# A change to a kernel

A Trainium2 kernel in raw Bass. Each change is traced through the code before it is run; then its result is given, and at the end why.

## The inputs

From the reference program:

~~~python
D_MODEL = 1024
BATCH = 1
SEQ = 512
DEPTH = 2
GLA_HEADS = 4
GLA_DK = 64
GLA_DV = 128
GLA_GATE_RANK = 16
GLA_GATE_TEMP = 16.0
GLA_CHUNK = 64
NSA_HEADS = 8
NSA_KV_GROUPS = 2
NSA_HPG = NSA_HEADS // NSA_KV_GROUPS
NSA_DH = 64
NSA_CMP_BLOCK = 32
NSA_CMP_STRIDE = 16
NSA_CMP_HIDDEN = 128
NSA_SEL_BLOCK = 64
NSA_TOPN = 16
NSA_WINDOW = 512
NSA_QBLOCK = 128
NSA_BRANCHES = 3
SGU_WIDTH = 2 * D_MODEL
SGU_GROUPS = 8
SGU_CHUNK = 128
FFN_HIDDEN = 4 * D_MODEL
NORM_EPS = 1e-6
NEG_BIG = -1e30
POS_BIG = 1e30
EVEN_PROJ_SIZES = (GLA_HEADS * GLA_DK, GLA_HEADS * GLA_DK, GLA_HEADS * GLA_DV, GLA_GATE_RANK, GLA_HEADS * GLA_DV, NSA_HEADS * NSA_DH, NSA_KV_GROUPS * NSA_DH, NSA_KV_GROUPS * NSA_DH, NSA_KV_GROUPS * NSA_DH, NSA_KV_GROUPS * NSA_DH, NSA_KV_GROUPS * NSA_DH, NSA_KV_GROUPS * NSA_DH, NSA_HEADS * NSA_BRANCHES)
EVEN_PROJ_WIDTH = sum(EVEN_PROJ_SIZES)
EVEN_MIX_WIDTH = GLA_HEADS * GLA_DV + NSA_HEADS * NSA_DH
DEPTH_2 = 1
HEAD_DIM = 64
N_HEADS_B = 4
def setup_inputs(seed=0):
    out = dict(first_inputs(seed))
    for name, value in second_inputs(seed + 1).items():
        if name != "x":
            out[name + "_2"] = value
    return out
def setup_inputs(seed=0):
    import zlib
    import numpy as np
    out = dict(_drawn_inputs(seed))
    spreads = {}
    factors = {'nsa_gate_b': 4.701,
     'o_ln_g': 3.8,
     'o_ln_b': 8.0,
     'b_ada_2': 6.216,
     'norm_mix_2': 8.0,
     'norm_ffn_2': 8.0,
     'norm_final_2': 2.781}
    for name, (base, spread) in spreads.items():
        noise = np.random.default_rng([zlib.crc32(name.encode()), seed]).standard_normal(out[name].shape)
        drawn = base * np.exp(spread * noise) if base else spread * noise
        out[name] = jnp.asarray(drawn.astype(out[name].dtype))
    for name, factor in factors.items():
        out[name] = (out[name] * factor).astype(out[name].dtype)
    return out
~~~

## The kernel

This version passes the check below. Parts that the changes do not touch are left out, as marked.

~~~python
from contextlib import ExitStack
import numpy as np
import concourse.bass as bass
from concourse import mybir
F32 = mybir.dt.float32
F32R = mybir.dt.float32r
I32 = mybir.dt.int32
ALU = mybir.AluOpType
ACT = mybir.ActivationFunctionType
AX = mybir.AxisListType
P = 128
SEQ, D = 512, 1024
NT = SEQ // P
DK = D // P
EPS = 1e-6
NEG = -1e30
TILE = 2048
HD = 64
# ... lines 19 to 23 left out
CMP_N, CMP_STRIDE, CMP_BLOCK = 31, 16, 32
# ... lines 25 to 33 left out
        self.engine, self.semaphore, self.n = engine, semaphore, 0
    def link(self, instruction):
        instruction.then_inc(self.semaphore, 1)
        self.n = self.n + 1
        self.engine.wait_ge(self.semaphore, self.n)
    def enter(self, it, links):
        self.base, self.links = self.n, links
# ... lines 41 to 45 left out
        self.first, self.count, self.unit, self.done, self.per = first, count, unit, done, per
E_IN = ("small", "gq", "gk", "gv0", "kc", "gv1", "nq0", "nq1", "ks_kw", "vs_vw", "gr0", "gr1")
# ... lines 48 to 58 left out
    for name, count, units in order:
# ... lines 60 to 64 left out
def program(nc, A, out):
    S, N_TILES, N_UNITS = plan()
    TWO_PIECES = tuple(E_IN.index(name) for name in ("small", "ks_kw", "vs_vw"))
    ctx = ExitStack()
    def loaded(n):
        return 16 * (n // 2 + 1) + 16 * sum(t <= n and t % 2 == n % 2 for t in TWO_PIECES)
# ... lines 71 to 81 left out
    with ctx:
# ... lines 83 to 95 left out
        w_raw = sb("w_raw", [P, 2, TILE])
        w_hi = sb("w_hi", [P, 2, TILE], F32R)
        w_lo = sb("w_lo", [P, 2, TILE], F32R)
# ... lines 99 to 101 left out
        ident = sb("ident", [P, P])
        ones = sb("ones", [P, P])
        causal = sb("causal", [P, P])
        cols = sb("cols", [P, 174])
        col_bias = sb("col_bias", [P, 2, DK])
        col_mod = sb("col_mod", [P, 4, DK])
        small = sb("small", [P, 64])
        ss = sb("ss", [P, 16])
        rstd = sb("rstd", [P, 16])
        root = sb("root", [P, 17])
# ... lines 112 to 115 left out
        col_gain = cols[:, 0:48].rearrange("p (g k) -> p g k", g=6)
# ... lines 117 to 127 left out
        W_, M_, R_, E_, X_, Y_ = 0, 4, 20, 24, 34, 66
        work = place("work", [P, 2, SEQ], W_)
        const_rows = place("const_rows", [P, 3, P], W_)
        m = place("m", [P, NT, D], M_)
        row_gain = place("row_gain", [P, D], R_)
        x_hi = place("x_hi", [P, DK, SEQ], X_, F32R)
        x_lo = place("x_lo", [P, DK, SEQ], X_ + 16, F32R)
# ... lines 135 to 216 left out
        ps = ctx.enter_context(nc.psum_tensor("ps", [P, 8, 512], F32))
        ps_flat = ps[:, :, :].rearrange("p b c -> p (b c)")
        def sem(name):
            return ctx.enter_context(nc.semaphore(name))
        w_loaded = [sem("w_loaded_even"), sem("w_loaded_odd")]
        w_hi_ready, w_lo_ready = sem("w_hi_ready"), sem("w_lo_ready")
        mm_done, bank_free = sem("mm_done"), sem("bank_free")
        acc_free, h2_ready = sem("acc_free"), sem("h2_ready")
        x_loaded, consts_loaded, gains_loaded = [sem(f"x_loaded{t}") for t in range(NT)], sem("consts_loaded"), sem("gains_loaded")
        consts_turned, consts_taken, mod_rows_loaded = sem("consts_turned"), sem("consts_taken"), sem("mod_rows_loaded")
        e_loaded, rows_loaded = sem("e_loaded"), sem("rows_loaded")
        ws_loaded, bs_loaded = sem("ws_loaded"), sem("bs_loaded")
        x_squares = sem("x_squares")
        squares, xs_ready = sem("squares"), sem("xs_ready")
        xt_done, x_hi_ready, x_ready = sem("xt_done"), sem("x_hi_ready"), sem("x_ready")
# ... lines 232 to 259 left out
        ada_rows, ada_spread, ada_mod, c_ready = sem("ada_rows"), sem("ada_spread"), sem("ada_mod"), sem("c_ready")
        ws_summed = sem("ws_summed")
        h_ready, gate_used, y_value, y_hi_ready, cmp_loaded, cmp_x_ready, cmp_back = (sem(x) for x in (
# ... lines 263 to 269 stand in the diff
        w_e, w_eo = rows(A["e_w_in"][0]), rows(A["e_w_out"][0])
        w_f1, w_f2 = [rows(A["ffn_w1"][l]) for l in range(2)], [rows(A["ffn_w2"][l]) for l in range(2)]
        w_o, w_oo = rows(A["o_w_in"][0]), rows(A["o_w_out"][0])
# ... lines 273 to 275 left out
        def by8(t, s):
            return t[:, s, :].rearrange("p (k c) -> p k c", k=8)
# ... lines 278 to 285 left out
        def h2_base(name):
            base = {"f0_0": 0, "f0_1": 12, "f0_2": 24, "f1_0": 32, "f1_1": 44, "f1_2": 56, "g_0": 64, "g_1": 76}
            return base[name]
        HALVED = ("e_out", "f0_down2", "o_out", "f1_down2", "s_out", "g_down1")
        def sum_done(pass_no, t):
            st = S[PASSES[pass_no]]
            if PASSES[pass_no] in HALVED:
                return st.done + st.count - 2 + ((1, 2, 3, 5) if pass_no == 10 else (1, 2, 4, 5))[t]
# ... lines 294 to 300 stand in the diff
            return ps[:, bank_, c:c + 256]
        mixed_after = {6: (0, 1), 7: (2, 3), 8: (4,), 9: (5, 6), 10: (7, 8), 11: (9,), 12: (10, 11), 13: (12, 13),
# ... lines 303 to 307 left out
        ada_column = {0: 0, 1: 1, 3: 2, 4: 3}
        N_UNITS_E = [(it, t, half) for it in range(4) for t in (3, 1, 2, 0) for half in range(2)]
# ... lines 310 to 316 stand in the diff
        lo_parts = {4: (11, 0), 5: (11, 1), 13: (12, 0), 14: (12, 1)}
        def r_during(u):
# ... lines 319 to 367 left out
        def _(sp):
            def load(n, slot, pieces):
                if not isinstance(n, int) or n >= 2:
                    sp.wait_ge(w_lo_ready, n - 1)
                for dst, src in pieces:
                    sp.dma_start(dst, src).then_inc(w_loaded[slot], 16)
# ... lines 374 to 383 left out
            def load_rows(name, w, first_chunk):
                st = S[name]
                def body(i, q, it):
                    s = (st.first + q) % 2
                    load(i + st.first, s, [(by2(w_raw, s), w[:, bass.ds(i * 2 + first_chunk, 2), :])])
                tiles(sp, st, body)
            def load_pairs(name, w, first_block):
                st = S[name]
                with sp.Fori(0, st.count // 2) as it:
                    for q, col in ((0, first_block * P), (1, DFF + first_block * P)):
                        s = (st.first + q) % 2
# ... lines 395 to 402 stand in the diff
                two = {"ks_kw": (KS, KW), "vs_vw": (VS, VW)}
                name, s = E_IN[i], i % 2
                if name == "small":
                    load(i, s, [(by8(w_raw, s)[:, :, P:208], w_e[:, :, GLR + RANK - 80:GLR + RANK]),
                                (by8(w_raw, s)[:, :, 208:256], w_e[:, :, NG + NG_COLS - 48:NG + NG_COLS])])
                elif name in two:
                    load(i, s, [(by8(w_raw, s)[:, :, q * P:(q + 1) * P], w_e[:, :, c:c + P])
# ... lines 410 to 418 stand in the diff
            row_load(24, 1, 48, A["b_ada_2"][0].rearrange("(k p) -> k p", p=P))
            row_load(72, 1, 16, A["o_ln_g"][0].rearrange("(k p) -> k p", p=P))
            row_load(0, 2, 16, A["o_ln_b"][0].rearrange("(k p) -> k p", p=P))
# ... lines 422 to 428 stand in the diff
                             A["nsa_cmp_w1"][0, x].rearrange("(a q) h -> q a h", q=P)).then_inc(cmp_loaded, 16)
            for i in range(4, len(E_IN)):
                load_e(i)
            for i, chunk in enumerate(E_OUT):
                n = S["e_out"].first + i
                load(n, n % 2, [(by2(w_raw, n % 2), w_eo[:, 2 * chunk:2 * chunk + 2, :])])
            sp.wait_ge(n_taken, N_N // 2)
            row(A["norm_g"][0, 1])
            load_cols("f0_up0", w_f1[0], 0)
            def mlp_loads(l, rows_before, h_before, src):
                load_rows(f"f{l}_down0", w_f2[l], 0)
                sp.wait_ge(h_ready, h_before)
# ... lines 441 to 450 left out
            sp.wait_ge(h_ready, 8)
# ... lines 452 to 455 left out
            sp.wait_ge(y_ready, 16)
# ... lines 457 to 474 left out
            for t in range(3):
                sp.wait_ge(final_done, t + 1)
                sp.dma_start(out[0, t * P:(t + 1) * P, :], m[:, t, :]).then_inc(stored, 16)
            sp.wait_ge(last_second, 1)
            sp.dma_start(out[0, 3 * P:4 * P, D // 2:D], m[:, 3, D // 2:D]).then_inc(stored, 16)
            sp.wait_ge(stored, 16 * 5)
        @block.gpsimd
        def _(pool):
            chain = Chain(pool, pool_chain)
            nc.gpsimd.memset(ident[:, :], 0.0).then_inc(pool_chain, 1)
# ... lines 485 to 491 left out
            chain.link(nc.gpsimd.affine_select(out=ident[:, :], in_=ident[:, :], compare_op=ALU.not_equal, fill=1.0,
                                               base=0, pattern=[[-1, P]], channel_multiplier=1))
            chain.link(nc.gpsimd.affine_select(out=causal[:, :], in_=causal[:, :], compare_op=ALU.is_ge, fill=NEG,
                                               base=0, pattern=[[-1, P]], channel_multiplier=1))
            nc.gpsimd.memset(small[:, 22:23], EPS)
            nc.gpsimd.memset(ones[:, :], 1.0).then_inc(consts_made, 1)
            chain.link(nc.gpsimd.affine_select(out=gla_mask[:, :], in_=gla_mask[:, :], compare_op=ALU.is_ge, fill=0.0,
                                               base=0, pattern=[[1, P]], channel_multiplier=-1))
            chain.link(nc.gpsimd.affine_select(out=gla_mask[:, CH:P], in_=gla_mask[:, CH:P], compare_op=ALU.is_ge,
                                               fill=0.0, base=-CH, pattern=[[0, CH]], channel_multiplier=1))
            nc.gpsimd.memset(am[:, :, :, :], 0.0)
            nc.gpsimd.memset(cmp_hid[:, :, :], 0.0)
            nc.gpsimd.memset(small[:, 21:22], 4.0 * EPS)
# ... lines 505 to 510 stand in the diff
                                            base=P * t - (CMP_BLOCK - 1), pattern=[[-CMP_STRIDE, 32]],
                                            channel_multiplier=1)
# ... lines 513 to 571 left out
            nc.gpsimd.iota(col_no[:, 0:256], pattern=[[1, 256]], base=0, channel_multiplier=0).then_inc(f_made, 1)
            nc.gpsimd.iota(col_no[:, 256:257], pattern=[[0, 1]], base=0, channel_multiplier=1).then_inc(f_made, 1)
# ... lines 574 to 578 left out
        def _(act):
            chain = Chain(act, act_chain)
            def split_hi(n, slot, arrived, used):
                act.wait_ge(w_loaded[slot], arrived)
                if not isinstance(used, int) or used > 0:
                    act.wait_ge(mm_done, used)
                nc.scalar.activation(w_hi[:, slot, :], w_raw[:, slot, :], ACT.Copy).then_inc(w_hi_ready, 1)
# ... lines 586 to 609 left out
            def square_m(t, e, src, dst):
                c = e % 16
                return nc.scalar.activation(dst, src, ACT.Square, scale=1.0 / 32.0, accum_out=ss[:, c:c + 1])
            def root_of(t, e, src, dst):
                c = e % 16
                chain.link(square_m(t, e, src, dst))
                nc.scalar.activation(root[:, c:c + 1], ss[:, c:c + 1], ACT.Sqrt, bias=small[:, 22:23]).then_inc(squares, 1)
            def root_table():
# ... lines 618 to 627 stand in the diff
                    act.wait_ge(xt_done, x_base(p, a) + (3, 4, 3, 4, 7, 8, 7, 8)[k])
                    if k in (2, 3, 6, 7) or (k >= 2 and p >= 4):
                        act.wait_ge(x_ready, x_base(p, a) + k - 1)
                    if p >= 4 and k % 2:
                        nc.scalar.activation(dst, src, ACT.Identity, scale=gain,
                                             bias=col_bias[:, p - 4, k:k + 1]).then_inc(x_hi_ready, 1)
                    elif p >= 4:
                        value = work[:, k // 2 % 2, 0:256]
                        chain.link(nc.scalar.activation(value, src, ACT.Identity, scale=gain, bias=col_bias[:, p - 4, k:k + 1]))
                        nc.scalar.activation(dst, value, ACT.Copy).then_inc(x_hi_ready, 1)
                    else:
                        nc.scalar.activation(dst, src, ACT.Copy, scale=gain).then_inc(x_hi_ready, 1)
# ... lines 640 to 643 left out
            def post(pass_no, e, partial, h_before, p):
# ... lines 645 to 657 left out
                def head_split_hi(i):
                    act.wait_ge(w_loaded[(n + i) % 2], loaded(n + i))
                    nc.scalar.activation(head_hi[p, i][:, :], w_raw[:, (n + i) % 2, :], ACT.Copy).then_inc(w_hi_ready, 1)
# ... lines 661 to 676 left out
                if p < 5:
                    split_hi(n + 2, n % 2, loaded(n + 2), st.done + st.count + 1)
# ... lines 679 to 682 left out
            def cload(dst, src, s=consts_loaded):
                act.dma_start(dst, src, allow_slow_non_contiguous=True).then_inc(s, 16)
            cload(const_rows[0:32, 0, :], A["norm_g"].rearrange("l (f two) (k p) -> two (l f) k p", two=2, p=P)[0], gains_loaded)
            act.wait_ge(consts_made, 1)
            root_table()
# ... lines 688 to 708 stand in the diff
            N_E = 3
            cload(b_forget[:, :], A["b_forget_2"][0].rearrange("(k o) -> k o", o=1), mod_rows_loaded)
            def take_in(x):
                i, f = e_unit(x)
                name, bank_ = E_IN[i], x % 3
                src = ps[:, bank_, :]
                act.wait_ge(mm_done, x + 1)
                if name == "small" and f == 0:
                    o = nc.scalar.activation(f_row[HD:P, :], src[HD:P, :], ACT.Copy)
                elif name == "small":
# ... lines 719 to 732 left out
                elif name in ("nq0", "nq1"):
                    for z in range(2):
                        r = slice(z * HD, (z + 1) * HD)
                        nc.scalar.activation(nq_s[r, 4 * (name == "nq1") + 2 * f + z, :], ps[r, bank_, :], ACT.Copy,
                                             scale=HD ** -0.5).then_inc(heads_hi, 1)
                    return
                elif name == "ks_kw":
                    if f == 0:
                        act.wait_ge(gla_mm, 2)
                    for g in range(2):
                        r, other = slice(g * HD, (g + 1) * HD), slice((1 - g) * HD, (2 - g) * HD)
                        nc.scalar.activation(key_hi[f][g][r, :], ps[r, bank_, :], ACT.Copy).then_inc(heads_hi, 1)
                        nc.scalar.activation(key_hi[f][g][other, :], ps[r, bank_, :], ACT.Copy).then_inc(heads_hi, 1)
# ... lines 746 to 752 left out
            def gate_logs():
                act.wait_ge(consts_taken, 3)
# ... lines 755 to 759 left out
                for b_ in range(2):
                    nc.scalar.activation(t1[:, b_, :], t1[:, b_, :], ACT.Ln, bias=1.0).then_inc(gla_pre, 1)
# ... lines 762 to 793 left out
            def ahead_of(x):
# ... lines 795 to 798 left out
                if x == 18:
                    act.wait_ge(gn_mm, 1)
                    nc.scalar.activation(gn_sum[:, :], ps[:, 4, :], ACT.Sqrt, scale=4.0 / P,
                                         bias=small[:, 21:22]).then_inc(gn_ms, 1)
# ... lines 803 to 862 left out
            def n_exp(u, z):
# ... lines 864 to 868 left out
                nc.scalar.activation(n_prob[:, u % 2, z, 0:nk], ps[:, 2 * (u % 2) + z, 0:nk], ACT.Exp, scale=-1.0,
                                     bias=n_stat(u)[:, z:z + 1], accum_out=n_stat(u)[:, 2 + z:3 + z]).then_inc(n_exped, 1)
# ... lines 871 to 1048 left out
            def take_filled(j):
# ... lines 1050 to 1059 left out
                elif name == "s_qkb":
                    nc.scalar.activation(q_kb[:, 2 * i + f, :], src, ACT.Copy,
                                         scale=HD ** -0.5 if i == 0 else 1.0).then_inc(bank_free, 1)
# ... lines 1063 to 1110 left out
            for part in range(2):
                st, base, up_base = S[f"g_up{part}"], h2_base(f"g_{part}"), 12 * part
                def turn(i, q, it, st=st, base=base, up_base=up_base, ahead=False):
                    if not ahead:
                        split_next(st, i, q, it)
                    for f in range(2):
                        if q == 0:
                            unit_wait(st, i, f)
                            act.wait_ge(h2_ready, it * 2 + (base + f + 1))
# ... lines 1120 to 1141 left out
            nc.scalar.activation(m[:, 2, :], m[:, 2, :], ACT.Copy, scale=rstd[:, 10:11]).then_inc(final_done, 1)
            first, second = slice(0, D // 2), slice(D // 2, D)
# ... lines 1144 to 1148 left out
            nc.scalar.activation(root[:, 11:12], ss[:, 12:13], ACT.Sqrt, bias=ss[:, 11:12]).then_inc(squares, 1)
            act.wait_ge(tail_gained, 2)
            act.wait_ge(tail_rstd, 2)
            nc.scalar.activation(m[:, 3, first], m[:, 3, first], ACT.Copy, scale=rstd[:, 11:12]).then_inc(last_first, 1)
# ... lines 1153 to 1155 left out
        def _(dve):
            chain = Chain(dve, dve_chain)
            def split_lo(n, slot):
                dve.wait_ge(w_hi_ready, n + 1)
                nc.vector.tensor_tensor(w_lo[:, slot, :], w_raw[:, slot, :], w_hi[:, slot, :].bitcast(F32),
                                        ALU.subtract).then_inc(w_lo_ready, 1)
# ... lines 1162 to 1171 left out
            def rooted(e):
                c = e % 16
                dve.wait_ge(squares, e + 1)
                chain.link(nc.vector.reciprocal(rstd[:, c:c + 1], root[:, c:c + 1]))
            def normed(t, e):
# ... lines 1177 to 1187 stand in the diff
                    dve.wait_ge(x_hi_ready, x_base(p, a) + k + 1)
                    if p >= 4 and k % 2:
                        rest = work[:, k // 2 % 2, 256:512]
                        chain.link(nc.vector.scalar_tensor_tensor(rest, turned_piece(p, a, k), col_gain[:, p, k:k + 1],
                                                                  hi.bitcast(F32), ALU.mult, ALU.subtract))
                        o = nc.vector.tensor_scalar(dst, rest, col_bias[:, p - 4, k:k + 1], None, ALU.add)
                    elif p >= 4:
                        o = nc.vector.tensor_tensor(dst, work[:, k // 2 % 2, 0:256], hi.bitcast(F32), ALU.subtract)
# ... lines 1196 to 1198 left out
                    o.then_inc(x_ready, 1)
            def head_split_lo(p, i):
                n = S[HEADS[p]].first + i
                dve.wait_ge(w_hi_ready, n + 1)
                nc.vector.tensor_tensor(head_lo[p, i][:, :], w_raw[:, n % 2, :], head_hi[p, i][:, :].bitcast(F32),
                                        ALU.subtract).then_inc(w_lo_ready, 1)
            def split_counted(n):
                dve.wait_ge(w_lo_ready, n)
                split_lo(n, n % 2)
# ... lines 1208 to 1211 left out
            def post(pass_no, e, partial, row_no, p):
                n = S[HEADS[p]].first
                dve.wait_ge(rows_loaded, 16 * row_no)
                def gained(t):
                    dve.wait_ge(squares, e + 2 * (t // 2) + t + 1)
# ... lines 1217 to 1239 left out
                normed(2, e + 6)
                normed(3, e + 7)
                turned_lo(p, 1)
                dve.wait_ge(w_lo_ready, n + 2)
                split_lo(n + 2, n % 2)
            def add_sum(pass_no, t):
                dve.wait_ge(mm_done, sum_done(pass_no, t))
# ... lines 1247 to 1274 stand in the diff
                    dve.wait_ge(gla_pre, b_ + 1)
                    chain.link(nc.vector.tensor_scalar(cum[:, b_, :], cum[:, b_, :], 0.0, None, ALU.min))
                    chain.link(nc.vector.tensor_tensor(cum[:, b_, :], cum[:, b_, :], t1[:, b_, :], ALU.subtract))
# ... lines 1278 to 1281 left out
                    nc.vector.tensor_tensor(k_end[:, b_, :].rearrange("p (n c) -> p n c", c=CH),
                                            c3[:, :, CH - 1:CH].broadcast_to([P, 8, CH]), c3,
                                            ALU.subtract).then_inc(gla_log, 1)
# ... lines 1285 to 1316 left out
            def cmp_max(w):
# ... lines 1318 to 1327 left out
                nc.vector.tensor_tensor(flat, flat, stat.unsqueeze(2).broadcast_to([P, 16, 32]),
                                        ALU.subtract).then_inc(cmp_less, 1)
# ... lines 1330 to 1349 left out
            def heads_low(x):
                bank_ = x % 3
# ... lines 1352 to 1358 left out
            def keys_low(x):
                bank_, f = x % 3, x - 16
                for g in range(2):
                    r, other = slice(g * HD, (g + 1) * HD), slice((1 - g) * HD, (2 - g) * HD)
                    dve.wait_ge(heads_hi, 8 + 4 * f + 2 * g + 2)
                    for dst in (r, other):
                        o = nc.vector.tensor_tensor(key_lo[f][g][dst, :], ps[r, bank_, :],
                                                    key_hi[f][g][r, :].bitcast(F32), ALU.subtract)
                o.then_inc(bank_free, 1)
# ... lines 1368 to 1376 stand in the diff
                if x == 5:
                    nc.vector.memset(state[:, :, 0, :], 0.0)
# ... lines 1379 to 1399 left out
                if x == 17:
# ... lines 1401 to 1403 left out
                    nc.vector.reciprocal(gn_sum[:, :], gn_sum[:, :]).then_inc(gn_rs, 1)
# ... lines 1405 to 1435 left out
            def n_take(pair):
                it, t, half = N_UNITS_E[2 * pair]
                toks = slice(t * P, (t + 1) * P)
# ... lines 1439 to 1441 left out
                nc.vector.tensor_tensor(lo, src, hi.bitcast(F32), ALU.subtract).then_inc(n_taken, 1)
# ... lines 1443 to 1449 left out
            def gla_part(hd):
                dve.wait_ge(gla_hi_ready, hd + 1)
                nc.vector.tensor_tensor(gla_lo[:, hd, :], o_gla[:, hd, :], gla_hi[:, hd, :].bitcast(F32),
                                        ALU.subtract).then_inc(gla_ready, 1)
            def split_lo_part(n, part):
                dve.wait_ge(w_hi_ready, n + 1)
                c = slice(part * TILE // 2, (part + 1) * TILE // 2)
                o = nc.vector.tensor_tensor(w_lo[:, n % 2, c], w_raw[:, n % 2, c], w_hi[:, n % 2, c].bitcast(F32), ALU.subtract)
                if part:
                    o.then_inc(w_lo_ready, 1)
# ... lines 1460 to 1489 left out
            def mlp_up(l, part):
                st = S[f"f{l}_up{part}"]
                columns = ada_taken_at.get((l, part), {})
                for i in range(st.count):
                    if part or i > 1:
                        split_next(st, i, i)
                    for f in range(2):
# ... lines 1497 to 1499 left out
                        blk = slice(i * 2 + f, i * 2 + f + 1)
# ... lines 1501 to 1748 left out
            def mg_part(f):
                dve.wait_ge(y_hi_ready, 16 + f + 1)
                nc.vector.tensor_tensor(mg_lo[:, f, :], gate_of(f), mg_hi[:, f, :].bitcast(F32),
                                        ALU.subtract).then_inc(mg_ready, 1)
# ... lines 1753 to 1775 left out
            def swiglu_pair(st, part, it, ahead):
                for q in range(2):
# ... lines 1778 to 1781 left out
                    for f in range(2):
                        blk, w_ = bass.ds(it * 2 + f, 1), work[:, f:f + 1, :]
# ... lines 1784 to 1788 left out
                        two_parts(h2_hi[:, blk, :], h2_lo[:, blk, :], w_).then_inc(h2_ready, 1)
# ... lines 1790 to 1810 left out
            def ended(t, cols, done):
# ... lines 1812 to 1814 left out
                nc.vector.tensor_tensor(h[:, t, cols], h[:, t, cols], m[:, t, cols], ALU.add).then_inc(h_ready, 1)
# ... lines 1816 to 1828 left out
            def rooted_for_act(e):
                c = e % 16
                dve.wait_ge(squares, e + 1)
                nc.vector.reciprocal(rstd[:, c:c + 1], root[:, c:c + 1]).then_inc(tail_rstd, 1)
# ... lines 1833 to 1841 left out
            nc.vector.tensor_scalar(m[:, 3, halves[1]], m[:, 3, halves[1]], rstd[:, 11:12], None,
                                    ALU.mult).then_inc(last_second, 1)
        @block.tensor
        def _(pe):
            def mm3(dst, a_hi, a_lo, b_hi, b_lo, start, stop_):
                nc.tensor.matmul(dst, a_hi, b_hi, start=start, stop=False)
                nc.tensor.matmul(dst, a_hi, b_lo, start=False, stop=False)
# ... lines 1849 to 1867 stand in the diff
                    c = (t % 2) * P
                    o = nc.tensor.transpose(turned_piece(p, t // 2, k)[:, c:c + P], m[:, t, k * P:(k + 1) * P], ident[:, :])
                    if t % 2:
                        o.then_inc(xt_done, 1)
            def head_tile(p, st, i, a, first, between=None):
                n, toks, base = st.first + i, slice(256 * a, 256 * a + 256), x_base(p, a)
                hi, lo = head_by8(head_hi, p, i), head_by8(head_lo, p, i)
                pe.wait_ge(w_hi_ready, n + 1)
                if first:
                    if a == 0:
                        pe.wait_ge(bank_free, st.unit + 2 * i + 2)
                    pe.wait_ge(w_lo_ready, n + 1)
                    begun = 0 if a else 3
                    for k, f in ([(k, f) for f in range(2) for k in range(begun)] +
                                 [(k, f) for k in range(begun, DK) for f in range(2)]):
                        pe.wait_ge(x_ready, base + max(k + 1, begun + f if begun else 1))
# ... lines 1884 to 1889 left out
                for f in range(2):
                    dst, blk = ps[:, (st.unit + 2 * i + f) % 4, toks], slice(f * P, (f + 1) * P)
# ... lines 1892 to 1898 left out
                pe.wait_ge(w_lo_ready, n + 1)
                for f in range(2):
                    dst, blk = ps[:, (st.unit + 2 * i + f) % 4, toks], slice(f * P, (f + 1) * P)
# ... lines 1902 to 1905 left out
            def turned_tile(st, i, source=None, q=None, after=None):
                s = (st.first + (i if q is None else q)) % 2
                pe.wait_ge(w_lo_ready, i + (st.first + 1))
                hi, lo = by8(w_hi, s), by8(w_lo, s)
                for f in range(2):
                    b_ = (st.unit + 2 * (i if q is None else q) + f) % 4
                    pe.wait_ge(bank_free, i * 2 + (st.unit + f + 1))
                    blk = slice(f * P, (f + 1) * P)
                    for k in range(DK):
                        if source is not None and f == 0:
                            pe.wait_ge(x_ready, DK * source + k + 1)
# ... lines 1917 to 1928 left out
            def straight_tile(st, i, q):
                s = (st.first + q) % 2
                pe.wait_ge(w_lo_ready, i + (st.first + 1))
                hi, lo = by8(w_hi, s), by8(w_lo, s)
                for t in range(NT):
# ... lines 1934 to 1936 left out
                    for k in range(DK):
                        toks = slice(t * P, (t + 1) * P)
# ... lines 1939 to 1942 left out
            def wide_tile(st, i):
                s, (j, part) = (st.first + i) % 2, divmod(i, 2)
                pe.wait_ge(w_lo_ready, st.first + i + 1)
                hi, lo = by4(w_hi, s), by4(w_lo, s)
                for t in range(NT):
                    toks = slice(t * P, (t + 1) * P)
# ... lines 1949 to 1992 left out
            def summed(name, pass_no, a_hi, a_lo, ready=None, base=0, by_token=False, before=None, order=(2, 3, 0, 1)):
                st = S[name]
                def part(i, t):
                    pe.wait_ge(w_lo_ready, st.first + i + 1)
                    last = pass_no == 10 and (i, t) == (st.count - 1, NT - 1)
                    if ready is not None:
                        pe.wait_ge(ready, i * 2 + (base + 2))
                    s, toks = (st.first + i) % 2, slice(t * P, (t + 1) * P)
                    hi, lo = by2(w_hi, s), by2(w_lo, s)
                    for half in range(2):
                        for kk in range(2):
                            k, cols = i * 2 + kk, slice(half * 512, half * 512 + 512)
# ... lines 2005 to 2026 left out
            pe.wait_ge(consts_made, 1)
            warm(8)
# ... lines 2029 to 2036 stand in the diff
                    nc.tensor.transpose(ps[:, 2 + which, 0:count], const_rows[0:count, which, :],
                                        ident[0:count, 0:count]).then_inc(consts_turned, 1)
# ... lines 2039 to 2047 stand in the diff
                if name == "small" and f == 1:
                    pe.wait_ge(bank_free, 4 + 1)
                    for t in range(NT):
                        o = nc.tensor.transpose(ps[:, bank_, t * 32:(t + 1) * 32], f_row[96:128, t * P:(t + 1) * P],
                                                ident[96:128, 96:128])
                elif name in ("gv0", "gv1", "vs_vw"):
                    for t in (2 * f, 2 * f + 1):
                        for k in range(DK):
                            toks = slice(t * P, (t + 1) * P)
                            o = mm3(ps[:, bank_, (t % 2) * 256:(t % 2) * 256 + 256], x_hi[:, k, toks], x_lo[:, k, toks],
                                    hi[:, k, :], lo[:, k, :], k == 0, k == DK - 1)
# ... lines 2059 to 2083 stand in the diff
                for b_ in range(2):
                    nc.tensor.matmul(ps[:, 6 + b_, :], w_gate[HD:HD + RANK, b_ * P:(b_ + 1) * P], f_row[HD:HD + RANK, :],
                                     start=True, stop=True).then_inc(gla_mm, 1)
# ... lines 2087 to 2099 left out
            def cmp_turn_back():
                pe.wait_ge(cmp_act, 1)
                n = HD + 2 * CMP_N
                nc.tensor.transpose(ps[:, 7, 320:320 + n], cmp_rows[0:n, :], ident[0:n, 0:n]).then_inc(cmp_back, 1)
# ... lines 2104 to 2137 left out
            def scores_gla(v):
                b_, t = divmod(v, 4)
                toks = slice(t * P, (t + 1) * P)
# ... lines 2141 to 2146 left out
            def turn_gla(v):
                b_, t = divmod(v, 4)
                toks = slice(t * P, (t + 1) * P)
                nc.tensor.transpose(ps[:, 3, P:2 * P], k_end[:, b_, toks], ident[:, :]).then_inc(gla_a, 1)
# ... lines 2151 to 2188 left out
            def gn_spreads():
                pe.wait_ge(gn_rs, 1)
                for hd in range(GLA_HEADS):
                    r = slice(32 * hd, 32 * hd + 32)
                    nc.tensor.matmul(ps[:, 3 + hd, :], ident[r, 32 * hd:32 * hd + 1].broadcast_to([32, P]), gn_sum[r, :],
                                     start=True, stop=True).then_inc(gn_spread, 1)
            def in_the_middle(x):
                if x == 15:
# ... lines 2197 to 2204 stand in the diff
                    gate_scores()
                if 8 <= x < 16:
                    ds_gla(x - 8)
# ... lines 2208 to 2229 left out
            def n_scores(u):
                it, t, half = N_UNITS_E[u]
                hd, g, nk, toks = 2 * it + half, it // 2, P * (t + 1), slice(t * P, (t + 1) * P)
# ... lines 2233 to 2268 left out
            def fill_r(x, k):
                i, f = divmod(x, 2)
                if k == 0:
                    pe.wait_ge(w_lo_ready, i + 1)
# ... lines 2273 to 2275 left out
                hi, lo, blk = by8(w_hi, i % 2), by8(w_lo, i % 2), slice(f * P, (f + 1) * P)
# ... lines 2277 to 2285 left out
            def e_part(i, t):
                st = S["e_out"]
                pe.wait_ge(w_lo_ready, st.first + i + 1)
                s, toks = (st.first + i) % 2, slice(t * P, (t + 1) * P)
                hi, lo = by2(w_hi, s), by2(w_lo, s)
                src_hi, src_lo = (gla_hi, gla_lo) if E_OUT[i] < 2 else (nsa_hi, nsa_lo)
                for half in range(2):
                    for kk in range(2):
                        k, cols_ = (2 * E_OUT[i] + kk) % 4, slice(half * 512, half * 512 + 512)
# ... lines 2295 to 2368 left out
            def far_unit(x):
# ... lines 2370 to 2374 left out
                hi, lo, blk = by8(w_hi, s), by8(w_lo, s), slice(f * P, (f + 1) * P)
# ... lines 2376 to 2391 left out
            def s_scores(u):
                s = u % 2
                dil_, it, t, half = S_UNITS[u]
                r, toks = slice(half * HD, (half + 1) * HD), slice(t * P, (t + 1) * P)
# ... lines 2396 to 2590 left out
~~~

## The check

Each version is built for the chip and then run in the instruction-level simulator with its race detector on. The run must end, and the outputs must be finite and agree with the reference within bounds. A version can fail by a data race, a semaphore race, a deadlock, NaN or inf, wrong values, a read of memory that it has not written, or a refusal by the build. The simulator fills memory that was never written with NaN and refuses most reads of bytes that still belong to an earlier tile. The race detector takes semaphore waits and drains, with what follows from them, as order. Queue order serves between TensorE's matmuls and transposes, except in the row-tile case below; on another engine it does not order a compute instruction's write after an earlier compute instruction's read, whatever the distance. It also counts as data races, when nothing orders them, two engines on one PSUM bank and 32-partition quadrant, reads included; two matmuls from different row tiles of one tiling mode into one bank and quadrant; and two Pool instructions in which different Q7 cores both read or both write the same 16 partitions, the cores being counted from each operand's start partition. A wait on an engine's compute instruction covers its earlier compute instructions. Most reads of SBUF or PSUM bytes last written under another tensor's name are refused, padding included.

## Change 1, to the kernel above

~~~diff
--- before.py
+++ after.py
@@ -263,7 +263,7 @@
             "h_ready", "gate_used", "y_value", "y_hi_ready", "cmp_loaded", "cmp_x_ready", "cmp_back"))
         final_done, stored = sem("final_done"), sem("stored")
         tail_gained, tail_rstd = sem("tail_gained"), sem("tail_rstd")
-        x2_rooted, x2_scaled = sem("x2_rooted"), sem("x2_scaled")
+        x1_half, w1_hi_half, w1_lo_half = sem("x1_half"), sem("w1_hi_half"), sem("w1_lo_half")
         last_first, last_second = sem("last_first"), sem("last_second")
         def rows(w):
             return w.rearrange("(k p) c -> p k c", p=P)
@@ -294,7 +294,10 @@
             return st.done + st.count - 1 + t + 1
         HEADS = {1: "f0_up0", 2: "o_u0", 3: "f1_up0", 4: "s_qk", 5: "g_up0"}
         def x_base(p, a):
-            return DK + 2 * DK * (p - 1) + DK * a
+            return 2 * DK * p + DK * a
+        def first_piece(k):
+            c = 256 * (k // 2 % 2)
+            return ps[:, 4 + 2 * (k // 4) + k % 2, c:c + 256]
         def turned_piece(p, a, k):
             bank_ = 4 * a + (S[HEADS[p]].unit + (0, 1, 0, 1, 2, 3, 2, 3)[k]) % 4
             c = (0, 0, 1, 1, 0, 0, 1, 1)[k] * 256
@@ -310,7 +313,7 @@
         N_N = len(N_UNITS_E)
         DENSE_E = 2 * E_IN.index("gr0")
         def e_unit(x):
-            return {1: (1, 0), 2: (0, 1)}.get(x, divmod(x, 2))
+            return {1: (1, 0), 2: (1, 1), 3: (0, 1)}.get(x, divmod(x, 2))
         r_first = {DENSE_E + 1: 2, DENSE_E + 2: 12, DENSE_E + 3: 22}
         E_OUT = (2, 0, 1, 3)
         hi_parts = {2: (11, 0), 3: (11, 1), 11: (12, 0), 12: (12, 1)}
@@ -395,8 +398,10 @@
                         load(it * 2 + (st.first + q), s, [(by8(w_raw, s), w[:, :, bass.ds(it * 256 + col, 256)])])
             def row(src):
                 sp.dma_start(row_gain[:, :], src.partition_broadcast(P)).then_inc(rows_loaded, 16)
-            for t in range(NT):
+            def load_x(t):
                 sp.dma_start(h[:, t, :], A["x"][0, t * P:(t + 1) * P, :]).then_inc(x_loaded[t], 16)
+            def row_load(first, which, count, src):
+                sp.dma_start(const_rows[first:first + count, which, :], src, allow_slow_non_contiguous=True).then_inc(consts_loaded, 16)
             def load_e(i):
                 first = {"gq": GQ, "gk": GK, "gv0": GV, "gv1": GV + 256, "kc": KC, "nq0": NQ, "nq1": NQ + 256,
                          "gr0": GR, "gr1": GR + 256}
@@ -410,9 +415,12 @@
                                 for q, c in enumerate(two[name])])
                 else:
                     load(i, s, [(by8(w_raw, s), w_e[:, :, first[name]:first[name] + 256])])
-            def row_load(first, which, count, src):
-                sp.dma_start(const_rows[first:first + count, which, :], src, allow_slow_non_contiguous=True).then_inc(consts_loaded, 16)
+            load_x(0)
+            load_x(1)
             load_e(0)
+            load_e(1)
+            load_x(2)
+            load_x(3)
             row_load(0, 1, 8, A["norm_mix_2"][0].rearrange("(k p) -> k p", p=P))
             row_load(8, 1, 8, A["norm_ffn_2"][0].rearrange("(k p) -> k p", p=P))
             row_load(16, 1, 8, A["c_2"][0].rearrange("(k p) -> k p", p=P))
@@ -422,7 +430,7 @@
             row_load(16, 2, 2, A["gla_b_gate"][0].rearrange("(k p) -> k p", p=P))
             row_load(18, 2, 4, A["gla_norm"][0])
             row_load(22, 2, 32, A["nsa_cmp_pos"][0].rearrange("x (a b) d -> (x a) (b d)", b=2))
-            for i in range(1, 4):
+            for i in range(2, 4):
                 load_e(i)
             for x in range(2):
                 sp.dma_start(cmp_w1[x][:, :, :],
@@ -505,6 +513,9 @@
             pool.wait_ge(w_hi_ready, 1)
             used = [by8(w_, 0)[:, :, P:2 * P] for w_ in (w_lo, w_raw, w_hi)]
             nc.gpsimd.tensor_tensor(used[0], used[1], used[2].bitcast(F32), ALU.subtract).then_inc(w_lo_ready, 1)
+            pool.wait_ge(w_hi_ready, 2)
+            second = [by8(w_, 1)[:, :, P:2 * P] for w_ in (w_lo, w_raw, w_hi)]
+            nc.gpsimd.tensor_tensor(second[0], second[1], second[2].bitcast(F32), ALU.subtract).then_inc(w_lo_ready, 1)
             for t in range(NT):
                 for tile_, fill in ((cmp_add, NEG), (cmp_one, 0.0)):
                     nc.gpsimd.affine_select(out=tile_[:, t, :], in_=tile_[:, t, :], compare_op=ALU.is_ge, fill=fill,
@@ -618,10 +629,15 @@
                 nc.scalar.activation(root[:, 16:17], small[:, 22:23], ACT.Sqrt)
             def bank_pair(t):
                 return ps_flat[:, t * 1024:(t + 1) * 1024]
-            def first_hi():
+            def first_hi(a):
                 for k in range(DK):
-                    act.wait_ge(xt_done, k + 1)
-                    nc.scalar.activation(x_hi[:, k, :], ps[:, k, :], ACT.Copy, scale=col_gain[:, 0, k:k + 1]).then_inc(x_hi_ready, 1)
+                    act.wait_ge(xt_done, x_base(0, a) + k - k % 4 + (4 if k % 4 else 3))
+                    if k % 4 >= 2:
+                        act.wait_ge(x_ready, x_base(0, a) + k - 1)
+                    nc.scalar.activation(x_hi[:, k, 256 * a:256 * a + 256], first_piece(k), ACT.Copy,
+                                         scale=col_gain[:, 0, k:k + 1]).then_inc(x_hi_ready, 1)
+            def sqrt_of(t, bias):
+                nc.scalar.activation(root[:, t:t + 1], ss[:, t:t + 1], ACT.Sqrt, bias=bias).then_inc(squares, 1)
             def turned_hi(p, a):
                 for k in range(DK):
                     src, dst, gain = turned_piece(p, a, k), x_hi[:, k, 256 * a:256 * a + 256], col_gain[:, p, k:k + 1]
@@ -688,21 +704,22 @@
             act.wait_ge(x_loaded[0], 16)
             nc.scalar.activation(small[:, 0:1], h[:, 0, 0:1], ACT.Copy).then_inc(bank_free, 4)
             root_of(0, 0, h[:, 0, :], m[:, 0, :])
+            act.wait_ge(x_loaded[1], 16)
+            chain.link(square_m(1, 1, h[:, 1, 0:D // 2], m[:, 1, 0:D // 2]))
             act.wait_ge(x_squares, 1)
-            nc.scalar.activation(root[:, 1:2], ss[:, 1:2], ACT.Sqrt, bias=small[:, 22:23]).then_inc(squares, 1)
-            act.wait_ge(x_loaded[2], 16)
-            root_of(2, 2, h[:, 2, :], m[:, 2, :])
-            act.wait_ge(x_loaded[3], 16)
-            chain.link(square_m(3, 3, h[:, 3, 0:D // 2], m[:, 3, 0:D // 2]))
-            act.wait_ge(x_squares, 2)
-            nc.scalar.activation(root[:, 3:4], ss[:, 3:4], ACT.Sqrt, bias=ss[:, 15:16]).then_inc(squares, 1)
-            act.wait_ge(x2_rooted, 1)
-            nc.scalar.activation(m[:, 2, :], h[:, 2, :], ACT.Copy, scale=rstd[:, 2:3]).then_inc(x2_scaled, 1)
+            sqrt_of(1, ss[:, 15:16])
             act.wait_ge(w_loaded[0], loaded(0))
             nc.scalar.activation(by8(w_hi, 0)[:, :, P:2 * P], by8(w_raw, 0)[:, :, P:2 * P], ACT.Copy).then_inc(w_hi_ready, 1)
             act.wait_ge(consts_taken, 1)
-            first_hi()
-            split_hi(1, 1, loaded(1), 0)
+            first_hi(0)
+            act.wait_ge(w_loaded[1], loaded(1))
+            nc.scalar.activation(by8(w_hi, 1)[:, :, 0:P], by8(w_raw, 1)[:, :, 0:P], ACT.Copy).then_inc(w1_hi_half, 1)
+            nc.scalar.activation(by8(w_hi, 1)[:, :, P:2 * P], by8(w_raw, 1)[:, :, P:2 * P], ACT.Copy).then_inc(w_hi_ready, 1)
+            act.wait_ge(x_squares, 2)
+            sqrt_of(2, small[:, 22:23])
+            act.wait_ge(x_loaded[3], 16)
+            root_of(3, 3, h[:, 3, :], m[:, 3, :])
+            first_hi(1)
             cload(w_gate[HD:HD + RANK, :], A["gla_w_gate"][0], e_loaded)
             cload(gate_rows[:, :], A["nsa_gate_b"][0].partition_broadcast(P), e_loaded)
             cload(cmp_w2[:, :, :], A["nsa_cmp_w2"][0].rearrange("x h d -> h x d"), e_loaded)
@@ -1177,11 +1194,12 @@
                 c = e % 16
                 rooted(e)
                 nc.vector.tensor_scalar(m[:, t, :], h[:, t, :], rstd[:, c:c + 1], None, ALU.mult).then_inc(xs_ready, 1)
-            def first_lo():
+            def first_lo(a):
                 for k in range(DK):
-                    dve.wait_ge(x_hi_ready, k + 1)
-                    nc.vector.scalar_tensor_tensor(x_lo[:, k, :], ps[:, k, :], col_gain[:, 0, k:k + 1],
-                                                   x_hi[:, k, :].bitcast(F32), ALU.mult, ALU.subtract).then_inc(x_ready, 1)
+                    toks = slice(256 * a, 256 * a + 256)
+                    dve.wait_ge(x_hi_ready, x_base(0, a) + k + 1)
+                    nc.vector.scalar_tensor_tensor(x_lo[:, k, toks], first_piece(k), col_gain[:, 0, k:k + 1],
+                                                   x_hi[:, k, toks].bitcast(F32), ALU.mult, ALU.subtract).then_inc(x_ready, 1)
             def turned_lo(p, a):
                 for k in range(DK):
                     hi, dst = x_hi[:, k, 256 * a:256 * a + 256], x_lo[:, k, 256 * a:256 * a + 256]
@@ -1247,28 +1265,29 @@
                 nc.vector.tensor_tensor(m[:, t, :], m[:, t, :], bank_pair(t), ALU.add).then_inc(m_added, 1)
             nc.vector.memset(small[:, 16:17], 0.0).then_inc(h2_ready, 2)
             nc.vector.memset(small[:, 17:18], 0.0).then_inc(gate_used, 2)
-            def square_x(t, cols, start, c):
+            def square_x(t, cols, base, c):
                 dve.wait_ge(x_loaded[t], 16)
                 nc.vector.tensor_tensor_reduce(out=m[:, t, cols], in0=h[:, t, cols], in1=h[:, t, cols], scale=1.0 / D,
-                                               scalar=start, op0=ALU.mult, op1=ALU.add,
+                                               scalar=base, op0=ALU.mult, op1=ALU.add,
                                                accum_out=ss[:, c:c + 1]).then_inc(x_squares, 1)
-            square_x(1, slice(0, D), 0.0, 1)
+            square_x(1, slice(D // 2, D), EPS, 15)
             dve.wait_ge(consts_turned, 1)
             nc.vector.tensor_copy(cols[:, 0:32], ps[:, 0, 0:32]).then_inc(consts_taken, 1)
             normed(0, 0)
-            square_x(3, slice(D // 2, D), EPS, 15)
-            dve.wait_ge(squares, 3)
-            nc.vector.reciprocal(rstd[:, 2:3], root[:, 2:3]).then_inc(x2_rooted, 1)
-            normed(1, 1)
-            rooted(3)
-            for half in range(2):
-                cols_ = slice(half * D // 2, (half + 1) * D // 2)
-                nc.vector.tensor_scalar(m[:, 3, cols_], h[:, 3, cols_], rstd[:, 3:4], None, ALU.mult).then_inc(xs_ready, 1)
-            first_lo()
+            rooted(1)
+            nc.vector.tensor_scalar(m[:, 1, 0:D // 2], h[:, 1, 0:D // 2], rstd[:, 1:2], None, ALU.mult).then_inc(x1_half, 1)
+            nc.vector.tensor_scalar(m[:, 1, D // 2:D], h[:, 1, D // 2:D], rstd[:, 1:2], None, ALU.mult).then_inc(xs_ready, 1)
+            first_lo(0)
+            square_x(2, slice(0, D), 0.0, 2)
+            dve.wait_ge(w1_hi_half, 1)
+            nc.vector.tensor_tensor(by8(w_lo, 1)[:, :, 0:P], by8(w_raw, 1)[:, :, 0:P], by8(w_hi, 1)[:, :, 0:P].bitcast(F32),
+                                    ALU.subtract).then_inc(w1_lo_half, 1)
+            normed(2, 2)
+            normed(3, 3)
+            first_lo(1)
             for which, (first, count) in ((1, (32, 88)), (2, (120, 54))):
                 dve.wait_ge(consts_turned, which + 1)
                 nc.vector.tensor_copy(cols[:, first:first + count], ps[:, 2 + which, 0:count]).then_inc(consts_taken, 1)
-            split_counted(1)
             def gate_sums():
                 dve.wait_ge(e_masks, 1)
                 for b_ in range(2):
@@ -1368,9 +1387,9 @@
             def in_between(x):
                 if x == 2:
                     gate_sums()
-                if x == 3:
+                if x == 4:
                     dve.wait_ge(e_loaded, 16 * 3)
-                    dve.wait_ge(bank_free, 4 + 3)
+                    dve.wait_ge(bank_free, 4 + 4)
                     nc.vector.tensor_tensor(branch_gate[:, :, :], branch_gate[:, :, :],
                                             gate_rows[:, :].unsqueeze(1).broadcast_to([P, NT, NG_COLS]),
                                             ALU.add).then_inc(gates_added, 1)
@@ -1849,19 +1868,21 @@
                 return nc.tensor.matmul(dst, a_lo, b_hi, start=False, stop=stop_)
             def warm(count):
                 for _ in range(count):
-                    nc.tensor.matmul(ps[:, 7, 3 * P:4 * P], ones[:, :], ident[:, :], start=True, stop=True)
-            def first_transposes():
-                for t in range(NT):
-                    if t == 2:
-                        pe.wait_ge(x2_scaled, 1)
-                    else:
-                        pe.wait_ge(xs_ready, min(t, 2) + 1)
-                    for k in range(DK):
-                        if t == NT - 1 and k == DK // 2:
-                            pe.wait_ge(xs_ready, 4)
-                        o = nc.tensor.transpose(ps[:, k, t * P:(t + 1) * P], m[:, t, k * P:(k + 1) * P], ident[:, :])
-                        if t == NT - 1:
-                            o.then_inc(xt_done, 1)
+                    nc.tensor.matmul(ps[:, 3, 3 * P:4 * P], ones[:, :], ident[:, :], start=True, stop=True)
+            def first_transposed(t):
+                if t == 1:
+                    pe.wait_ge(x1_half, 1)
+                else:
+                    pe.wait_ge(xs_ready, t + 1)
+                if t == 2:
+                    pe.wait_ge(x_ready, DK)
+                for k in range(DK):
+                    if t == 1 and k == DK // 2:
+                        pe.wait_ge(xs_ready, 2)
+                    c = (t % 2) * P
+                    o = nc.tensor.transpose(first_piece(k)[:, c:c + P], m[:, t, k * P:(k + 1) * P], ident[:, :])
+                    if t % 2:
+                        o.then_inc(xt_done, 1)
             def transposed(p, t):
                 pe.wait_ge(xs_ready, 4 * p + t + 1)
                 for k in range(DK):
@@ -2029,8 +2050,8 @@
             pe.wait_ge(gains_loaded, 16)
             nc.tensor.transpose(ps[:, 0, 0:32], const_rows[0:32, 0, :], ident[0:32, 0:32]).then_inc(consts_turned, 1)
             warm(4)
-            pe.wait_ge(consts_taken, 1)
-            first_transposes()
+            first_transposed(0)
+            first_transposed(1)
             def later_consts():
                 pe.wait_ge(consts_loaded, 16 * 9)
                 for which, count in ((1, 88), (2, 54)):
@@ -2039,9 +2060,7 @@
             def dense(x, middle):
                 i, f = e_unit(x)
                 name, s, bank_ = E_IN[i], i % 2, x % 3
-                if f == 0 and x < 2:
-                    pe.wait_ge(w_hi_ready, i + 1)
-                elif f == 0:
+                if f == 0:
                     pe.wait_ge(w_lo_ready, i + 1)
                 pe.wait_ge(bank_free, x + 2)
                 hi, lo = by8(w_hi, s), by8(w_lo, s)
@@ -2059,25 +2078,28 @@
                         if t % 2 == 0:
                             middle(x)
                 else:
-                    blk = slice(f * P, (f + 1) * P) if name != "small" else slice(P, 2 * P)
-                    behind = {0: 3, 1: DK}.get(x)
-                    for k in range(DK + behind if x < 2 else 0):
-                        if k < DK:
-                            if x == 0:
-                                pe.wait_ge(x_ready, k + 1)
-                            nc.tensor.matmul(ps[:, bank_, :], hi[:, k, blk], x_hi[:, k, :], start=(k == 0), stop=False)
-                            nc.tensor.matmul(ps[:, bank_, :], hi[:, k, blk], x_lo[:, k, :], start=False, stop=False)
-                        if k == behind:
-                            pe.wait_ge(w_lo_ready, i + 1)
-                        if k >= behind:
-                            kk = k - behind
-                            o = nc.tensor.matmul(ps[:, bank_, :], lo[:, kk, blk], x_hi[:, kk, :], start=False, stop=(kk == DK - 1))
-                    for k in range(DK if x >= 2 else 0):
+                    blk = slice(f * P, (f + 1) * P)
+                    for k in range(DK):
                         o = mm3(ps[:, bank_, :], hi[:, k, blk], lo[:, k, blk], x_hi[:, k, :], x_lo[:, k, :],
                                 k == 0, k == DK - 1)
                         if k == 3:
                             middle(x)
                 o.then_inc(mm_done, 1)
+            def first_unit(x, a):
+                i, f = e_unit(x)
+                toks, base = slice(256 * a, 256 * a + 256), x_base(0, a)
+                hi, lo = by8(w_hi, i), by8(w_lo, i)
+                blk = slice(f * P, (f + 1) * P) if x else slice(P, 2 * P)
+                pe.wait_ge(*((w_hi_ready, 1), (w1_hi_half, 1), (w_hi_ready, 2))[x])
+                for k in range(DK):
+                    pe.wait_ge(x_ready, base + k + 1)
+                    nc.tensor.matmul(ps[:, x, toks], hi[:, k, blk], x_hi[:, k, toks], start=(k == 0), stop=False)
+                    nc.tensor.matmul(ps[:, x, toks], hi[:, k, blk], x_lo[:, k, toks], start=False, stop=False)
+                pe.wait_ge(*((w_lo_ready, 1), (w1_lo_half, 1), (w_lo_ready, 2))[x])
+                for k in range(DK):
+                    o = nc.tensor.matmul(ps[:, x, toks], lo[:, k, blk], x_hi[:, k, toks], start=False, stop=(k == DK - 1))
+                if a:
+                    o.then_inc(mm_done, 1)
             def gate_scores():
                 pe.wait_ge(e_loaded, 16 * 3)
                 pe.wait_ge(bank_free, 4 + 1)
@@ -2197,8 +2219,16 @@
                     cmp_scores(0)
                 if x == 16:
                     cmp_products(1)
+            first_unit(0, 0)
+            first_unit(1, 0)
+            first_transposed(2)
+            first_transposed(3)
+            first_unit(2, 0)
             for x in range(DENSE_E):
-                dense(x, in_the_middle)
+                if x < 3:
+                    first_unit(x, 1)
+                else:
+                    dense(x, in_the_middle)
                 if x == 0:
                     later_consts()
                 if x == 1:
~~~

### Trace

1. The diff, in order.
- Semaphores: `x2_rooted`, `x2_scaled` go; `x1_half`, `w1_hi_half`, `w1_lo_half` arrive.
- `x_base` becomes 16p + 8a; `first_piece(k)` places the turned x in banks 4 to 7.
- `e_unit`: x=2 is (1,1), x=3 is (0,1).
- SP: x0, x1, tile 0, tile 1, x2, x3, const rows, then tiles 2 and 3.
- Pool: a second subtract, on columns P:2P of weight slot 1, raising `w_lo_ready`.
- ACT: `first_hi(a)`, `sqrt_of`; tile 1's hi split done in halves.
- DVE: `first_lo(a)`, new squares; the low part of tile 1's first half raises `w1_lo_half`; `split_counted(1)` is removed.
- DVE `in_between`: x==4 with `bank_free` 8.
- PE: `warm` in bank 3; `first_transposed`, `first_unit`; `dense` simplified, used from x=3.

2. Do the pieces collide between PE and ACT? k=0 and 2 lie in bank 4, k=1 and 3 in bank 5, k=4 and 6 in bank 6, k=5 and 7 in bank 7. The ACT threshold `x_base(0, a) + k - k % 4 + (4 if k % 4 else 3)` gives, for a=0, k=0: 3, k=1..3: 4, k=4: 7, k=5..7: 8. At 3 the transposes k=0,1,2 of t=1 are done, so bank 4 is finished; at 7 bank 6 is finished. For a=1 all thresholds rise by 8, matching 16 increments of `xt_done` in all. No collision.

3. ACT against DVE on one bank. DVE k waits `x_hi_ready` base+k+1, so it follows ACT k. ACT k=2 returns to bank 4 and waits `x_ready` base+1, which is DVE k=0; k=3 waits base+2; k=6 waits base+5; k=7 waits base+6. ACT k=4 goes to bank 6 while DVE may be in bank 4 or 5. The Trainium skill's PSUM page makes any two engines in one bank and quadrant a collision, reads included; these waits keep them apart.

4. Is reuse of banks 4 to 7 for t=2 safe? `if t == 2: pe.wait_ge(x_ready, DK)` waits for DVE's eighth read, which follows ACT's eighth. The constants' transpose into bank 4 comes after `first_unit(0, 1)`, whose k=7 wait is `x_ready` 16. `gate_scores` into banks 6 and 7 comes later still. Safe.

5. Bank 0 and the removed `pe.wait_ge(consts_taken, 1)`. DVE reads `ps[:, 0, 0:32]` before `first_lo(0)`. `first_unit(0, 0)` waits `x_ready` 1, a later DVE instruction, so the copy is covered. `warm(4)` runs in bank 3, which nobody reads then.

6. Norm counts. `squares`: root_of(0) 1, sqrt_of(1) 2, sqrt_of(2) 3, root_of(3) 4; `rooted(e)` waits e+1. For t=1, ss column 1 holds ACT's half and column 15 holds EPS plus DVE's half, through `x_squares` 1. For t=2 the sum is whole and the bias is `small[:, 22:23]`. `xs_ready` reaches 1, 2, 3, 4, and `x1_half` guards the first four transposes of t=1. Later passes wait 4p+t+1, still consistent.

7. Accumulation in halves. `first_unit(0, 0)` finishes its group on columns 0:256 before `first_unit(0, 1)` starts columns 256:512. By the skill's PSUM page the start clears bits of the whole bank, not data, and no group is then open there. `mm_done` rises only for a=1: 1, 2, 3. `dense(3)` waits `bank_free` 5, unit 0 taken, and writes bank 0. The gate wait 4+4 means unit 3 taken, now small's second unit. All agree.

8. Deadlock? PE needs `w1_lo_half` before the transposes of t=2. DVE reaches it after `first_lo(0)` and `square_x(2)`, needing x2 loaded and `w1_hi_half`. ACT gives that after `first_hi(0)`. Neither needs PE beyond the transposes of t=0 and 1. No cycle.

9. Slot 1 of the weights. Before, `w_lo_ready` 2 came from `split_counted(1)`, DVE's read of all of `w_raw[:, 1, :]`. Now it comes from Pool after `pool.wait_ge(w_hi_ready, 2)` and a read of columns P:2P only. Columns 0:P are read by DVE: `dve.wait_ge(w1_hi_half, 1)`, then the subtract raising `w1_lo_half`. Who waits on `w1_lo_half`? Only PE in `first_unit(1, ...)`.

10. Who next writes raw slot 1? SP's `load_e(3)` is "gv0", s = 3 % 2 = 1, writing the full `by8(w_raw, 1)`. Its guard is `sp.wait_ge(w_lo_ready, n - 1)`, value 2. `load_e(2)` waits value 1, and the x loads, rows and tiles 0 and 1 carry no wait. So SP knows only Pool's two subtracts and what they follow.

11. Does something behind Pool's second increment cover the DVE read? Pool follows ACT's `w_hi_ready` 2. ACT's preceding waits reach `x_ready` up to 6 in `first_hi(0)`, DVE's first pieces. The DVE subtract comes after `first_lo(0)` and `square_x(2)`; ACT's wait on `x_squares` 2 stands after the `w_hi_ready` increment. Pool has no wait on the new semaphore in the changed lines, and names made by this change cannot appear in unchanged lines. Thus DMA write of `w_raw[:, 1]` columns 0:P and DVE read of the same bytes have no order. On timing too, DVE may still be squaring x2 when Pool finishes.

12. The remaining slot hazards: tile 2's load into slot 0 waits `w_lo_ready` 1, Pool's whole use of that raw tile, after ACT's. It closes. DVE's later splits wait `w_hi_ready` n+1, raised by ACT, and likely no semaphore race appears there.

13. Weighing: arithmetic, banks and counts hold. The overwrite of raw slot 1 by tile 3's DMA, gated only by Pool's half, is unordered with DVE's read on every schedule. Wrong gq weights would be a possible consequence, but the unordered pair is met first. The forecast is a data race.

Verdict before the run: it fails with a data race (chance of passing: 4 in 100).

### Result

The version failed with a data race.

~~~text
RaceCondition: Single-core race (core 0)
WRITE(w_raw) without proper synchronization with prior op READ(w_raw) which is DVE instruction #21, but this WRITE is only synchronized with DVE instructions through #16. The current op is SDMA packets on HWDGE queue of SP (qSPDynamicHW) engines 0,1,2,3,4,5,6,7,8,9,10,11,12,13,14,15 (#17 on engine 0).
Prior Instruction I-3563 : DVE TensorTensor wait:S[w1_hi_half]>=1 out=[dt.float32r@w_lo_set+2048:[[4096, 128], [256, 8], [1, 128]]] in=[dt.float32@w_raw_set+2048:[[4096, 128], [256, 8], [1, 128]], dt.float32@w_hi_set+2048:[[4096, 128], [256, 8], [1, 128]]] op=AluOpType.subtract  update:S[w1_lo_half]++1
Current Instruction I-71 :  SP DMACopy wait:S[w_lo_ready]>=2 out=[dt.float32@w_raw_set+2048:[[4096, 128], [256, 8], [1, 256]]] in=[dt.float32@in_e_w_in_set+512:[[2856, 128], [365568, 8], [1, 256]]] queue=qSPDynamicHW mode=Copy oob_is_err=True cce_op=AluOpType.bypass single_packet=False ant_dge_precooked=True  update:S[w_loaded_odd]+=16
~~~

## Trying a fix

Steps 10 and 11 found it: I-71 is `load_e(3)`, released by `w_lo_ready` 2, and I-3563 is the DVE subtract raising `w1_lo_half`. SP sees DVE only through #16, not #21. SP must wait for `w1_lo_half`; a wait there leaves Pool's order alone.

~~~diff
--- before.py
+++ after.py
@@ -432,4 +432,6 @@
             row_load(22, 2, 32, A["nsa_cmp_pos"][0].rearrange("x (a b) d -> (x a) (b d)", b=2))
             for i in range(2, 4):
+                if i == 3:
+                    sp.wait_ge(w1_lo_half, 1)
                 load_e(i)
             for x in range(2):
~~~

SP then reaches tile 3's load only after both low halves of tile 1 are read, and the later rewrite of `w_hi` slot 1 follows that load. The DVE subtract needs x2, ACT's first half and the first transposes, all supplied without tile 3, so no cycle arises. No count changes. A second fault in left-out lines, where units 2 and 3 swapped, is the main risk, since the run stopped early; passing is likely. Chance of passing: 85 in 100.

The patched version passed the check.

The run confirms the cause in the simulator's check; the patched version was not run on a chip. It cures the fault: the reload now follows the DVE read.

SP issues in order, so the `cmp_w1` loads and later tiles wait too. "SP must wait" is too strong: Pool waiting for `w1_lo_half` before its second increment would order the reload as well. The forecast on the `w_hi` rewrite rests on left-out calls.

## Why change 1 failed

The deciding rule is the check's: semaphore waits, with what follows from them, are order, and a count covers only the instructions that raise it and what those follow. Before the change `split_counted(1)` on DVE read the whole slot and itself raised `w_lo_ready` to 2.

The Trainium skill's overview says that engines run in parallel and synchronize only through semaphores, so a chip is exposed too. The DMA could put gv0 weights under gq's low part. Whether it lands early enough is not run.

The trace in hindsight. The forecast was right, and by the real cause. Steps 9 to 11 decided it, and they hold. Step 12's remark on DVE's later splits rests on calls in left-out lines. The patched version's pass shows no fault of banks, counts or deadlock in the simulator; the patch leaves the code of steps 2 to 8 unchanged.

To carry over. When a change splits one reader of a reused buffer across two engines, check that the refill is ordered after both reads, by its own waits or by what those follow. An old count now raised by one engine's half covers the other half only where that increment follows the other read.
